# A change to a kernel

A Trainium2 kernel in Tile for eight cores. Each change is traced through the code before it is run; then its result is given, and at the end why.

## The inputs

From the reference program:

~~~python
D_MODEL = 1024
BATCH = 1
SEQ = 1024
DEPTH = 2
RET_HEADS = 4
RET_DK = 128
RET_DV = 256
RET_CHUNK = 128
RET_QK_W = RET_HEADS * RET_DK
RET_V_W = RET_HEADS * RET_DV
DN_HEADS = 8
DN_DK = 128
DN_DV = 128
DN_CHUNK = 64
DN_QK_W = DN_HEADS * DN_DK
DN_V_W = DN_HEADS * DN_DV
CONV_K = 4
CONV_W = 2 * DN_QK_W + DN_V_W
ROPE_BASE = 10000.0
EPS = 1e-6
SPLITS = (RET_QK_W, RET_QK_W, RET_V_W, RET_V_W,
          DN_QK_W, DN_QK_W, DN_V_W, DN_V_W, DN_HEADS, DN_HEADS,
          D_MODEL, D_MODEL)
IN_W = sum(SPLITS)
kernel_name = "hybrid_retention_gated_deltanet_parallel"
_drawn_inputs = setup_float32
def setup_float32(seed: int = 0) -> dict:
    key = jax.random.key(0)
    ks = jax.random.split(key, 12)
    f32 = jnp.float32
    x = jax.random.normal(ks[0], (BATCH, SEQ, D_MODEL), f32)
    norm_gain = 1.0 + 0.02 * jax.random.normal(ks[1], (DEPTH, D_MODEL), f32)
    w_in = jax.random.normal(ks[2], (DEPTH, D_MODEL, IN_W), f32) * D_MODEL ** -0.5
    conv_w = jax.random.normal(ks[3], (DEPTH, CONV_K, CONV_W), f32) * CONV_K ** -0.5
    a_log = jnp.log(jax.random.uniform(ks[4], (DEPTH, DN_HEADS), f32, 1.0, 16.0))
    dt = jnp.exp(jax.random.uniform(ks[5], (DEPTH, DN_HEADS), f32, np.log(1e-3), np.log(1e-1)))
    dt_bias = dt + jnp.log(-jnp.expm1(-dt))
    dn_norm_gain = 1.0 + 0.02 * jax.random.normal(ks[6], (DEPTH, DN_DV), f32)
    w_up_ret = jax.random.normal(ks[7], (DEPTH, RET_V_W, D_MODEL), f32) * RET_V_W ** -0.5
    w_up_dn = jax.random.normal(ks[8], (DEPTH, DN_V_W, D_MODEL), f32) * DN_V_W ** -0.5
    w_out = jax.random.normal(ks[9], (DEPTH, D_MODEL, D_MODEL), f32) * D_MODEL ** -0.5
    final_gain = 1.0 + 0.02 * jax.random.normal(ks[10], (D_MODEL,), f32)
    return {"x": x, "norm_gain": norm_gain, "w_in": w_in, "conv_w": conv_w, "a_log": a_log,
            "dt_bias": dt_bias, "dn_norm_gain": dn_norm_gain, "w_up_ret": w_up_ret,
            "w_up_dn": w_up_dn, "w_out": w_out, "final_gain": final_gain}
def setup_float32(seed=0):
    import zlib
    import numpy as np
    out = dict(_drawn_inputs(seed))
    spreads = {}
    factors = {'dn_norm_gain': 6.295, 'final_gain': 2.92}
    for name, (base, spread) in spreads.items():
        noise = np.random.default_rng([zlib.crc32(name.encode()), seed]).standard_normal(out[name].shape)
        drawn = base * np.exp(spread * noise) if base else spread * noise
        out[name] = __import__('jax').numpy.asarray(drawn.astype(out[name].dtype))
    for name, factor in factors.items():
        out[name] = (out[name] * factor).astype(out[name].dtype)
    return out
def setup_inputs():
    return {k: jnp.asarray(v).astype(jnp.bfloat16) for k, v in setup_float32(0).items()}
~~~

## The kernel

This version passes the check below. Parts that the changes do not touch are left out, as marked.

~~~python
import numpy as np
import ml_dtypes
import concourse.bass as bass
from concourse import mybir
BF = mybir.dt.bfloat16
F32 = mybir.dt.float32
ACT = mybir.ActivationFunctionType
ALU = mybir.AluOpType
AX = mybir.AxisListType
NWB = 8
P = 128
NCH = 8
D = 1024
EPS = 1e-6
GROUP = [list(range(8))]
def input_shard_spec():
    return {"x": (None, ("core_a", "core_b", "hbm"), None)}
def _tables():
    bf = ml_dtypes.bfloat16
    half = 64
    inv = np.power(10000.0, -np.arange(half, dtype=np.float64) / half)
    pos = np.arange(1024, dtype=np.float64)
    ang = inv[:, None] * pos[None, :]
    cos = np.concatenate([np.cos(ang)] * 2, 0)
    sin = np.concatenate([np.sin(ang)] * 2, 0)
    rope = np.concatenate([cos, sin], 1).astype(bf)
    eye = np.eye(P)
    rot = np.zeros((P, P))
    for m in range(64):
        rot[m + 64, m] = -1.0
        rot[m, m + 64] = 1.0
    idx = np.arange(P)
    triu = (idx[:, None] <= idx[None, :]).astype(np.float64)
    maskneg = np.where(idx[:, None] <= idx[None, :], 0.0, -30000.0)
    lv = []
    for m in (1, 2, 4, 8, 16, 32, 64):
        bi, bj = idx[:, None] // m, idx[None, :] // m
        full = np.where((bi == bj + 1) & (bi % 2 == 1), -1.0, 0.0)
        lv.append(full.reshape(P, 64 // m, 2, m)[:, :, 0, :].reshape(P, 64))
    consts = np.concatenate([eye, rot, triu, maskneg, np.ones((P, P)), -eye] + lv, 1).astype(bf)
    ret = []
    for c in range(8):
        h = c // 2
        lg = np.log1p(-np.power(2.0, -5.0 - h))
        mr = np.where(idx[:, None] <= idx[None, :], np.exp(-(idx[:, None] + 1.0) * lg), 0.0) * (P ** -0.5)
        kd = np.exp((P - 1 - idx) * lg) * (P ** -0.5)
        gd = np.full(P, np.exp(P * lg))
        qd = np.exp((idx + 1.0) * lg)
        ret.append(np.concatenate([mr, kd[:, None], gd[:, None], qd[:, None]], 1))
    return rope, consts, np.concatenate(ret, 0).astype(np.float32), triu.astype(np.float32)
def kernel(tc, ins, outs):
    nc = tc.nc
    V, S, G, T = nc.vector, nc.scalar, nc.gpsimd, nc.tensor
    rope_np, const_np, ret_np, triu_np = _tables()
    rope_d = nc.inline_tensor(rope_np, name="ropetab")
    const_d = nc.inline_tensor(const_np, name="consttab")
    ret_d = nc.inline_tensor(ret_np, name="rettab")
    triu_d = nc.inline_tensor(triu_np, name="triutab")
    pid = nc.sync.partition_id()
    w_in = ins["w_in"]
    from contextlib import ExitStack
    with ExitStack() as es:
        cp = es.enter_context(tc.sbuf_pool(name="const", bufs=1))
        wp = es.enter_context(tc.sbuf_pool(name="wts", bufs=1))
        ap = es.enter_context(tc.sbuf_pool(name="act", bufs=1))
        sp = es.enter_context(tc.sbuf_pool(name="small", bufs=2))
        pp = es.enter_context(tc.psum_pool(name="ps", bufs=1))
        def big():
            return pp.tile([P, 512], F32, tag="big", bufs=3, name="big")
        def inv():
            return pp.tile([P, 4, P], F32, tag="inv", bufs=3, name="inv")
        def misc(shape=None, dt=F32):
            return pp.tile(shape or [P, 512], dt, tag="misc", bufs=2, name="misc")
        xres = cp.tile([P, D], F32, name="xres")
        xb = ap.tile([P, D], BF, tag="sqq", name="xb")
        nc.sync.dma_start(out=xb[:], in_=ins["x"][0, :, :])
        cst = cp.tile([P, 6 * P + 7 * 64], BF, name="cst")
        nc.sync.dma_start(out=cst[:], in_=const_d[:, :])
        ident = cst[:, 0:P]
        rotm = cst[:, P:2 * P]
        triu = cst[:, 2 * P:3 * P]
        maskneg = cst[:, 3 * P:4 * P]
# ... lines 83 to 85 left out
        neghalf = cp.tile([P, 8], F32, name="neghalf")
        V.memset(neghalf[:], -0.5)
        warm = cp.tile([P, 1], F32, name="warm")
        S.activation(out=warm[:], in_=neghalf[:, 0:1], func=ACT.Exp)
        def rsqrt(out, in_, n):
            return G.tensor_tensor(out=out, in0=in_, in1=neghalf[:, 0:n], op=ALU.pow)
        DEPS = {"after": None}
        def dma(out, in_):
            i = nc.sync.dma_start(out=out, in_=in_)
            if DEPS["after"] is not None:
                tc.add_manual_dep(i.ins, DEPS["after"].name,
                                  mybir.DependencyInfo(mybir.DependencyClass.Sync, mybir.DependencyReason.DATA),
                                  reason="queue behind the gather")
            return i
        def colslice(l, off, n, dyn):
            return w_in[l, :, bass.ds(dyn + off, n)].rearrange("(kt p) c -> p kt c", p=P)
        def bc(src_1d, n, name, tag):
            t = sp.tile([P, n], BF, tag=tag, bufs=1, name=name)
            dma(t[:], src_1d.partition_broadcast(P))
            return t
        gains = []
        W = []
        def load_weights(l):
            w = {}
            w["gn"] = bc(ins["norm_gain"][l, :], D, "gn", "gn")
            w["ba"] = wp.tile([P, 8, 2], BF, tag="wba", name="wba")
            nc.sync.dma_start(out=w["ba"][:, :, 0:1], in_=colslice(l, 7168, 1, pid))
            nc.sync.dma_start(out=w["ba"][:, :, 1:2], in_=colslice(l, 7176, 1, pid))
            w["dn"] = wp.tile([P, 8, 384], BF, tag="wdn", name="wdn")
            nc.sync.dma_start(out=w["dn"][:, :, 0:P], in_=colslice(l, 4096, P, pid * P))
            sc = sp.tile([P, 2], BF, tag="sc", name="sc")
            nc.sync.dma_start(out=sc[:, 0:1], in_=ins["a_log"][l, bass.ds(pid, 1)].partition_broadcast(P))
            nc.sync.dma_start(out=sc[:, 1:2], in_=ins["dt_bias"][l, bass.ds(pid, 1)].partition_broadcast(P))
            w["sc"] = sc
            cw = sp.tile([P, 3, 4], BF, tag="cw", name="cw")
            for i, off in enumerate((1024, 0, 2048)):
                nc.sync.dma_start(out=cw[:, i, :], in_=ins["conv_w"][l, :, bass.ds(pid * P + off, P)].rearrange("t c -> c t"))
            w["cw"] = cw
            return w
        def load_weights1(l, w):
            for i, off in ((1, 3072), (2, 5120)):
                dma(w["dn"][:, :, i * P:(i + 1) * P], colslice(l, off, P, pid * P))
            if l == 0:
                dma(rope_t[:], rope_d[:, :])
                dma(rt[:], ret_d[bass.ds(pid * P, P), :])
            w["rt"] = wp.tile([P, 8, 384], BF, tag="wrt", name="wrt")
            dma(w["rt"][:, :, 0:P], colslice(l, 0, P, (pid >> 1) * P))
            dma(w["rt"][:, :, P:2 * P], colslice(l, 512, P, (pid >> 1) * P))
            dma(w["rt"][:, :, 2 * P:3 * P], colslice(l, 1024, P, pid * P))
            w["dg"] = bc(ins["dn_norm_gain"][l, :], P, "dg", "dg")
        def wload(src, c, name):
            t = wp.tile([P, 8, 512], BF, tag="ww", bufs=NWB, name=name)
            dma(t[:], src[:, c * 512:(c + 1) * 512].rearrange("(kt p) c -> p kt c", p=P))
            return t
        def load_weights2(l, w, keys):
            srcs = {"rz": w_in[l, :, 2048:3072], "dz": w_in[l, :, 6144:7168],
                    "gr": w_in[l, :, 7184:8208], "gd": w_in[l, :, 8208:9232],
                    "ur": ins["w_up_ret"][l, :, :], "ud": ins["w_up_dn"][l, :, :],
                    "o": ins["w_out"][l, :, :]}
            for key in keys:
                w[key] = [wload(srcs[key], c, "w" + key) for c in range(2)]
        W.append(load_weights(0))
        rope_t = cp.tile([P, 2 * D], BF, name="rope")
        rt = cp.tile([P, P + 3], F32, name="rett")
        triuf = cp.tile([P, P], F32, name="triuf")
        onesf = cp.tile([P, P], F32, name="onesf")
        nc.sync.dma_start(out=triuf[:], in_=triu_d[:, :])
        PM = [[cp.tile([P, 4, P], BF, name=f"PM{m}_{q}") for q in range(2)] for m in range(6)]
        def norm_half(src, c, ss):
            junk = ap.tile([P, 512], BF, tag="junk", bufs=2, name="junk")
            sl = slice(c * 512, (c + 1) * 512)
            S.activation(out=junk[:], in_=src[:, sl], func=ACT.Square, scale=1.0 / 32, accum_out=ss[:, c:c + 1])
        def norm_fin(ss):
            m = sp.tile([P, 1], F32, tag="ms", name="ms")
            V.tensor_scalar(out=m[:], in0=ss[:, 0:1], scalar1=ss[:, 1:2], scalar2=EPS, op0=ALU.add, op1=ALU.add)
            r = sp.tile([P, 1], F32, tag="rs", name="rs")
            return r, rsqrt(r[:], m[:], 1)
        def transpose8(src, dst, eng):
            ps = misc([P, 8, P], BF)
            for i in range(8):
                T.transpose(ps[:, i, :], src(i), ident)
            if eng is S:
                S.copy(dst, ps[:])
            else:
                V.tensor_copy(dst, ps[:])
        for l in range(2):
            w = W[l]
            if l == 0:
                ss = sp.tile([P, 2], F32, tag="ss", name="ss")
                for c in range(2):
                    norm_half(xb, c, ss)
            r, rpow = norm_fin(ss)
            xsrc = xb if l == 0 else xres
            hT = []
            hA = []
            for c in range(2):
                h = ap.tile([P, 512], BF, tag="h", bufs=2, name="h")
                hlast = V.scalar_tensor_tensor(out=h[:], in0=xsrc[:, c * 512:(c + 1) * 512], scalar=r[:, 0:1],
                                       in1=w["gn"][:, c * 512:(c + 1) * 512], op0=ALU.mult, op1=ALU.mult)
                ht = ap.tile([P, 4, P], BF, tag=f"hT{c}", name="hT")
                ps = misc([P, 4, P], BF)
                for i in range(4):
                    T.transpose(ps[:, i, :], h[:, i * P:(i + 1) * P], ident)
                hcopy = (S.copy if c == 0 else V.tensor_copy)(ht[:], ps[:])
                if c == 0:
                    hcopy0 = hcopy
                hT.append(ht)
                ha = ap.tile([P, 8, 4, P], BF, tag=f"hA{c}", name="hA")
                with tc.collective(replica_groups=GROUP, shared_outs=[ha[:]], sems=1, stream=f"ag{c}") as cc:
                    (rs_,) = cc.sems
                    inc = cc.remote_dma_broadcast_einops(ha[:], ht[:], remote_sem=rs_, repeat="R p k t -> S p R k t")
                    cc.wait_inc(rs_, inc, acquire=[ha[:]])
                hA.append(ha)
            DEPS["after"] = hcopy.ins
            if l == 0:
                load_weights1(0, W[0])
                load_weights2(0, W[0], ("rz", "dz", "gr", "gd", "ur", "ud", "o"))
                with tc.issue_after(hcopy.ins):
                    V.memset(onesf[:], 1.0)
                    V.tensor_copy(xres[:], xb[:])
                with tc.issue_after(rpow.ins):
                    for m in range(6):
                        for q in range(2):
# ... lines 209 to 212 left out
            DEPS["after"] = None
            def hcol(n, kt):
                return hA[kt // 4][:, n, kt % 4, :]
            def hrow(hf, kt):
                return hA[kt // 4][:, 4 * hf:4 * hf + 4, kt % 4, :]
            def tokproj(wt):
                ps = big()
                for kt in range(8):
                    T.matmul(ps[:], lhsT=hT[kt // 4][:, kt % 4, :], rhs=wt[:, kt, :], start=(kt == 0), stop=(kt == 7))
                return ps
            zs = ap.tile([P, 2, D], BF, tag="zs", name="zs")
            tg = ap.tile([P, 2, D], BF, tag="tg", name="tg")
            def token_z():
                for i, key in enumerate(("rz", "dz")):
                    for c in range(2):
                        ps = tokproj(w[key][c])
                        tz = ap.tile([P, 512], BF, tag="th", bufs=2, name="tz")
                        S.activation(out=tz[:], in_=ps[:], func=ACT.Tanh, scale=0.5)
                        V.scalar_tensor_tensor(out=zs[:, i, c * 512:(c + 1) * 512], in0=tz[:], scalar=1.0, in1=ps[:],
                                               op0=ALU.add, op1=ALU.mult)
                G.tensor_tensor(out=zs[:, 1, :].rearrange("p (a b) -> p a b", a=8), in0=zs[:, 1, :].rearrange("p (a b) -> p a b", a=8),
                                in1=w["dg"][:].unsqueeze(1).to_broadcast([P, 8, P]), op=ALU.mult)
            def token_g(which):
                for i in which:
                    for c in range(2):
                        ps = tokproj(w[("gr", "gd")[i]][c])
                        S.activation(out=tg[:, i, c * 512:(c + 1) * 512], in_=ps[:], func=ACT.Tanh, scale=0.5)
# ... lines 240 to 245 left out
            dg = ap.tile([P, 3, 4, P], BF, tag="diag", name="diag")
            cwf = sp.tile([P, 3, 4], F32, tag="cwf", name="cwf")
# ... lines 248 to 251 left out
            nega = sp.tile([P, 1], F32, tag="nega", name="nega")
            S.activation(out=nega[:], in_=w["sc"][:, 0:1], func=ACT.Exp)
            V.tensor_scalar(out=nega[:], in0=nega[:], scalar1=-1.0, scalar2=None, op0=ALU.mult)
            dtb = sp.tile([P, 1], F32, tag="dtb", name="dtb")
            V.tensor_copy(dtb[:], w["sc"][:, 1:2])
# ... lines 257 to 262 left out
            s2 = sp.tile([P, 2, 8], F32, tag="s2", name="s2")
            V.tensor_scalar(out=s2[:, 0, :], in0=pba[:, :, 0], scalar1=-1.0, scalar2=None, op0=ALU.mult)
            V.tensor_scalar(out=s2[:, 1, :], in0=pba[:, :, 1], scalar1=dtb[:, 0:1], scalar2=None, op0=ALU.add)
            ab = sp.tile([P, 2, 8], F32, tag="ab", name="ab")
# ... lines 267 to 269 left out
            spl = sp.tile([P, 2, 8], F32, tag="spl", name="spl")
            V.scalar_tensor_tensor(out=spl[:], in0=s2[:], scalar=0.0, in1=ab[:], op0=ALU.max, op1=ALU.add)
            lnb = sp.tile([P, 8], BF, tag="lnb", name="lnb")
            V.tensor_scalar(out=lnb[:], in0=spl[:, 0, :], scalar1=-1.0, scalar2=None, op0=ALU.mult)
            beta = sp.tile([P, 8], F32, tag="beta", name="beta")
            S.activation(out=beta[:], in_=spl[:, 0, :], func=ACT.Exp, scale=-1.0)
            g = sp.tile([P, 8], F32, tag="g", name="g")
            V.tensor_scalar(out=g[:], in0=spl[:, 1, :], scalar1=nega[:, 0:1], scalar2=None, op0=ALU.mult)
            gh = sp.tile([P, 2, 8], BF, tag="gh", name="gh")
# ... lines 279 to 283 left out
            gcs = sp.tile([P, 2, 8], F32, tag="gcs", name="gcs")
            V.tensor_copy(gcs[:], pgc[:])
            e1 = sp.tile([P, 8], F32, tag="e1", name="e1")
            S.activation(out=e1[:], in_=gcs[:, 0, :], func=ACT.Exp)
            V.scalar_tensor_tensor(out=e1[:], in0=e1[:], scalar=-1.0, in1=beta[:], op0=ALU.mult, op1=ALU.mult)
            e2 = sp.tile([P, 8], F32, tag="e2", name="e2")
            V.tensor_tensor(out=e2[:], in0=gcs[:, 1, :], in1=gcs[:, 0, :], op=ALU.subtract)
            S.activation(out=e2[:], in_=e2[:], func=ACT.Exp)
            e3 = sp.tile([P, 8], F32, tag="e3", name="e3")
            S.activation(out=e3[:], in_=gcs[:, 1, :], func=ACT.Exp)
            hb = sp.tile([P, 8], F32, tag="hb", name="hb")
            V.tensor_scalar(out=hb[:], in0=beta[:], scalar1=0.5, scalar2=None, op0=ALU.mult)
            EB = ap.tile([P, 8, P], BF, tag="EB", name="EB")
            DD = ap.tile([P, 8, P], BF, tag="DD", name="DD")
            DL = ap.tile([P, 8, P], BF, tag="DL", name="DL")
            ngc = sp.tile([P, 8], F32, tag="ngc", name="ngc")
# ... lines 300 to 318 left out
            raw = ap.tile([P, 3, D + 4], BF, tag="raw", name="raw")
            V.memset(raw[:, :, 0:3], 0.0)
            k2 = ap.tile([P, 8, P], BF, tag="k2", name="k2")
            v2 = ap.tile([P, 8, P], BF, tag="v2", name="v2")
            qT = ap.tile([P, D], BF, tag="qT", name="qT")
            def dn_proj(i):
                for hf in range(2):
                    ps = big()
                    for kt in range(8):
                        T.matmul(ps[:], lhsT=w["dn"][:, kt, i * P:(i + 1) * P],
                                 rhs=hrow(hf, kt), start=(kt == 0), stop=(kt == 7))
                    if hf == 0:
                        S.copy(raw[:, i, 3:3 + 512], ps[:])
                    else:
                        V.tensor_copy(raw[:, i, 3 + 512:3 + 1024], ps[:])
            def dn_conv(i, hf):
# ... lines 335 to 347 left out
                th = ap.tile([P, 512], BF, tag="th", bufs=2, name="th")
# ... lines 349 to 353 left out
            kT = ap.tile([P, 8, P], BF, tag="kT", name="kT")
            LT = ap.tile([P, 8, P], BF, tag="LT", name="LT")
            sq = ap.tile([P, 8, P], BF, tag="sqq", name="sq")
            kss = sp.tile([P, 8], F32, tag="kss", name="kss")
            rk = sp.tile([P, 8], F32, tag="rk", name="rk")
# ... lines 359 to 376 left out
            X = [ap.tile([P, 4, P], BF, tag=f"X{q}", name="X") for q in range(2)]
            Y = [ap.tile([P, 4, P], BF, tag=f"Y{q}", name="Y") for q in range(2)]
# ... lines 379 to 382 left out
            def half(t, m, odd):
                return t[:].rearrange("p n (b two m) -> p n b two m", two=2, m=m)[:, :, :, odd, :]
            for lv in range(7):
# ... lines 386 to 388 left out
                for q in range(2):
# ... lines 390 to 393 left out
                    if last:
                        pm = ap.tile([P, 4, 64], BF, tag=f"PL{q}", name="PL")
# ... lines 396 to 419 left out
            AK = ap.tile([P, 8, 2, P], BF, tag="AK", name="AK")
# ... lines 421 to 426 left out
            kbe = ap.tile([P, 8, P], BF, tag="kbe", name="kbe")
# ... lines 428 to 430 left out
            QA = ap.tile([P, 8, 2, P], BF, tag="QI", name="QA")
            V.tensor_tensor(out=QA[:, :, 0, :], in0=qT[:].rearrange("p (n t) -> p n t", n=8), in1=EB[:], op=ALU.mult)
            sqq = ap.tile([P, D], BF, tag="sqq", name="sqq")
# ... lines 434 to 437 left out
            cq = sp.tile([P, 8], F32, tag="cq", name="cq")
# ... lines 439 to 445 left out
            MN = ap.tile([P, 8, 2, P], BF, tag="MN", name="MN")
# ... lines 447 to 460 left out
            ods = ap.tile([P, 8, P], BF, tag="k2", name="ods")
            oss = sp.tile([P, 8], F32, tag="oss", name="oss")
            ofs = sp.tile([P, 8], F32, tag="ofs", name="ofs")
            Sp = None
            for n in range(8):
                if n < 7:
                    pS = inv()[:, 0, :]
                    T.matmul(pS, lhsT=MN[:, n, 1, :], rhs=bv[:, n, :], start=True, stop=(n == 0))
                    if n:
                        T.matmul(pS, lhsT=QA[:, n, 1, :], rhs=Sp[:], start=False, stop=True)
                    Sn = ap.tile([P, P], BF, tag="Sst", bufs=2, name="Sst")
                    if n:
                        V.scalar_tensor_tensor(out=Sn[:], in0=Sp[:], scalar=e3[:, n:n + 1], in1=pS, op0=ALU.mult, op1=ALU.add)
                    else:
                        V.tensor_copy(Sn[:], pS)
                po = misc([P, P])
                T.matmul(po[:], lhsT=MN[:, n, 0, :], rhs=bv[:, n, :], start=True, stop=(n == 0))
                if n:
                    T.matmul(po[:], lhsT=QA[:, n, 0, :], rhs=Sp[:], start=False, stop=True)
                oj = ap.tile([P, P], BF, tag="oj", bufs=2, name="oj")
                S.activation(out=oj[:], in_=po[:], func=ACT.Square, accum_out=oss[:, n:n + 1])
                V.tensor_scalar(out=ofs[:, n:n + 1], in0=oss[:, n:n + 1], scalar1=4.0 / P, scalar2=cq[:, n:n + 1],
                                op0=ALU.mult, op1=ALU.add)
                rsqrt(ofs[:, n:n + 1], ofs[:, n:n + 1], 1)
                S.mul(ods[:, n, :], po[:], ofs[:, n:n + 1])
                Sp = Sn
            od = ap.tile([P, 8, P], BF, tag="qT", name="od")
            with tc.collective(replica_groups=GROUP, shared_outs=[od[:]], sems=1, stream="ad") as cc:
                (rs_,) = cc.sems
                inc = cc.remote_dma_broadcast_einops(od[:], ods[:], remote_sem=rs_, rearrange="R P S F -> S P R F")
                cc.wait_inc(rs_, inc, acquire=[od[:]])
            rqk = ap.tile([P, 2, D], BF, tag="raw", name="rqk")
            qkT = ap.tile([P, 2, D], BF, tag="qkT", name="qkT")
            for i in range(2):
                for hf in range(2):
                    sl = slice(hf * 512, (hf + 1) * 512)
                    ps = big()
                    for kt in range(8):
                        T.matmul(ps[:], lhsT=w["rt"][:, kt, i * P:(i + 1) * P],
                                 rhs=hrow(hf, kt), start=(kt == 0), stop=(kt == 7))
                    S.copy(rqk[:, i, sl], ps[:])
                    ps2 = big()
                    T.matmul(ps2[:], lhsT=rotm, rhs=rqk[:, i, sl], start=True, stop=True)
                    ta = ap.tile([P, 512], BF, tag="ta", bufs=2, name="ta")
                    G.tensor_tensor(out=ta[:], in0=rqk[:, i, sl], in1=rope_t[:, hf * 512:(hf + 1) * 512], op=ALU.mult)
                    tb = ap.tile([P, 512], BF, tag="tb", bufs=2, name="tb")
                    V.tensor_tensor(out=tb[:], in0=ps2[:], in1=rope_t[:, D + hf * 512:D + (hf + 1) * 512], op=ALU.mult)
                    G.tensor_tensor(out=qkT[:, i, sl], in0=ta[:], in1=tb[:], op=ALU.add)
            rv = ap.tile([P, 8, P], BF, tag="diag", name="rv")
            for q in range(2):
                ps = big()
                for j in range(4):
                    n = 4 * q + j
                    for kt in range(8):
                        T.matmul(ps[:, j * P:(j + 1) * P], lhsT=hcol(n, kt), rhs=w["rt"][:, kt, 2 * P:3 * P],
                                 start=(kt == 0), stop=(kt == 7))
                S.copy(rv[:, 4 * q:4 * q + 4, :].rearrange("p a b -> p (a b)"), ps[:])
            rkd = ap.tile([P, 8, P], BF, tag="EB", name="rkd")
            ps = pp.tile([P, 8, P], BF, tag="big", bufs=3, name="pk")
            for n in range(8):
                T.transpose(ps[:, n, :], qkT[:, 1, n * P:(n + 1) * P], ident)
            S.mul(rkd[:], ps[:], rt[:, P:P + 1])
            sc = ap.tile([P, 8, P], BF, tag="DL", name="rsc")
            for q in range(2):
                ps = big()
                for j in range(4):
                    n = 4 * q + j
                    T.matmul(ps[:, j * P:(j + 1) * P], lhsT=qkT[:, 1, n * P:(n + 1) * P], rhs=qkT[:, 0, n * P:(n + 1) * P],
                             start=True, stop=True)
                V.tensor_tensor(out=sc[:, 4 * q:4 * q + 4, :], in0=ps[:].rearrange("p (a b) -> p a b", a=4),
                                in1=rt[:, 0:P].unsqueeze(1).to_broadcast([P, 4, P]), op=ALU.mult)
            ors = ap.tile([P, 8, 70], F32, tag="ors", name="ors")
            orsb = ors[:].bitcast(BF)
            R = ap.tile([P, 7, P], BF, tag="R", name="R")
            for q in range(2):
                pk = big()[:].rearrange("p (a b) -> p a b", a=4)
                for j in range(4):
                    n = 4 * q + j
                    if n < 7:
                        T.matmul(pk[:, j, :], lhsT=rkd[:, n, :], rhs=rv[:, n, :], start=True, stop=True)
                for j in range(4):
                    n = 4 * q + j
                    if n == 0:
                        V.tensor_copy(R[:, 0, :], pk[:, 0, :])
                    elif n < 7:
                        V.scalar_tensor_tensor(out=R[:, n, :], in0=R[:, n - 1, :], scalar=rt[:, P + 1:P + 2], in1=pk[:, j, :],
                                               op0=ALU.mult, op1=ALU.add)
            for q in range(2):
                po = big()[:].rearrange("p (a b) -> p a b", a=4)
                for j in range(4):
                    n = 4 * q + j
                    T.matmul(po[:, j, :], lhsT=sc[:, n, :], rhs=rv[:, n, :], start=True, stop=(n == 0))
                    if n:
                        T.matmul(po[:, j, :], lhsT=qkT[:, 0, n * P:(n + 1) * P], rhs=R[:, n - 1, :], start=False, stop=True)
                S.mul(orsb[:, 4 * q:4 * q + 4, 0:P], po, rt[:, P + 2:P + 3])
                for j in range(4):
                    n = 4 * q + j
                    V.bn_stats(out=ors[:, n, 64:70], in_=orsb[:, n, 0:P])
            orr = ap.tile([P, 8, 70], F32, tag="orr", name="orr")
            with tc.collective(replica_groups=GROUP, shared_outs=[orr[:]], sems=1, stream="ar") as cc:
                (rs_,) = cc.sems
                inc = cc.remote_dma_broadcast_einops(orr[:], ors[:], remote_sem=rs_, rearrange="R P S F -> S P R F")
                cc.wait_inc(rs_, inc, acquire=[orr[:]])
            orrb = orr[:].bitcast(BF)
            if l == 0:
                token_z()
            token_g((0, 1))
            if l == 0:
                W.append(load_weights(1))
                load_weights1(1, W[1])
                load_weights2(1, W[1], ("rz", "dz"))
            mv = sp.tile([P, 4, 2], F32, tag="mv", name="mv")
            for hh in range(4):
                V.bn_aggr(out=mv[:, hh, :], in_=orr[:, 2 * hh:2 * hh + 2, 64:70])
            rr = sp.tile([P, 4], F32, tag="rr", name="rr")
            V.tensor_scalar(out=rr[:], in0=mv[:, :, 1], scalar1=EPS, scalar2=4.0, op0=ALU.add, op1=ALU.mult)
            rsqrt(rr[:], rr[:], 4)
            og = [ap.tile([P, 8, P], BF, tag="kbe", name="ogr"), ap.tile([P, 8, P], BF, tag="kT", name="ogd")]
            for hh in range(4):
                V.tensor_scalar(out=og[0][:, 2 * hh:2 * hh + 2, :], in0=orrb[:, 2 * hh:2 * hh + 2, 0:P],
                                scalar1=mv[:, hh, 0:1], scalar2=rr[:, hh:hh + 1], op0=ALU.subtract, op1=ALU.mult)
            V.tensor_tensor(out=og[0][:], in0=og[0][:], in1=zs[:, 0, :].rearrange("p (a b) -> p a b", a=8), op=ALU.mult)
            yr = ap.tile([P, D], BF, tag="DL", name="yr")
            yb = ap.tile([P, D], BF, tag="DD", name="yb")
            def up(i, key, hook):
                gT = []
                for c in range(2):
                    if i == 0:
                        ps = pp.tile([P, 4, P], BF, tag="big", bufs=3, name="pg")
                    else:
                        ps = misc([P, 4, P], BF)
                    for a in range(4):
                        T.transpose(ps[:, a, :], og[i][:, 4 * c + a, :], ident)
                    t = ap.tile([P, 4, P], BF, tag=f"ogT{c}", name="ogT")
                    S.copy(t[:], ps[:])
                    gT.append(t)
                for c in range(2):
                    ps = big()
                    for kt in range(8):
                        T.matmul(ps[:], lhsT=gT[kt // 4][:, kt % 4, :], rhs=w[key][c][:, kt, :], start=(kt == 0), stop=(kt == 7))
                    hook(c, ps)
            def hook_r(c, ps):
                sl = slice(c * 512, (c + 1) * 512)
                V.scalar_tensor_tensor(out=yr[:, sl], in0=tg[:, 0, sl], scalar=1.0, in1=ps[:], op0=ALU.add, op1=ALU.mult)
            up(0, "ur", hook_r)
            for c in range(2):
                V.tensor_tensor(out=og[1][:, 4 * c:4 * c + 4, :], in0=od[:, 4 * c:4 * c + 4, :],
                                in1=zs[:, 1, c * 512:(c + 1) * 512].rearrange("p (a b) -> p a b", a=4), op=ALU.mult)
            yT = []
            def hook_d(c, ps):
                sl = slice(c * 512, (c + 1) * 512)
                V.scalar_tensor_tensor(out=yb[:, sl], in0=tg[:, 1, sl], scalar=1.0, in1=ps[:], op0=ALU.add, op1=ALU.mult)
                V.tensor_tensor(out=yb[:, sl], in0=yb[:, sl], in1=yr[:, sl], op=ALU.add)
                pt = misc([P, 4, P], BF)
                for a in range(4):
                    T.transpose(pt[:, a, :], yb[:, (4 * c + a) * P:(4 * c + a + 1) * P], ident)
                t = ap.tile([P, 4, P], BF, tag=f"PL{c}", name="yT")
                S.copy(t[:], pt[:])
                yT.append(t)
            up(1, "ud", hook_d)
            pso = [big(), big()]
            ss = sp.tile([P, 2], F32, tag="ss", name="ss")
            if l == 1:
                fgain = bc(ins["final_gain"][:], D, "gn", "fg")
            for g4 in range(4):
                c = g4 % 2
                for kt in range(4 * (g4 // 2), 4 * (g4 // 2) + 4):
                    T.matmul(pso[c][:], lhsT=yT[kt // 4][:, kt % 4, :], rhs=w["o"][c][:, kt, :], start=(kt == 0), stop=(kt == 7))
            for c in range(2):
                sl = slice(c * 512, (c + 1) * 512)
                V.scalar_tensor_tensor(out=xres[:, sl], in0=pso[c][:], scalar=0.5, in1=xres[:, sl], op0=ALU.mult, op1=ALU.add)
                norm_half(xres, c, ss)
        r, _ = norm_fin(ss)
        for c in range(2):
            sl = slice(c * 512, (c + 1) * 512)
            hf_ = ap.tile([P, 512], BF, tag="h", bufs=2, name="hf")
            V.scalar_tensor_tensor(out=hf_[:], in0=xres[:, sl], scalar=r[:, 0:1], in1=fgain[:, sl], op0=ALU.mult, op1=ALU.mult)
            fA = ap.tile([P, 8, 512], BF, tag=f"hA{c}", name="fA")
            with tc.collective(replica_groups=GROUP, shared_outs=[fA[:]], sems=1, stream=f"fin{c}") as cc:
                (rs_,) = cc.sems
                inc = cc.remote_dma_broadcast_einops(fA[:], hf_[:], remote_sem=rs_, repeat="R p f -> S p R f")
                cc.wait_inc(rs_, inc, acquire=[fA[:]])
            nc.sync.dma_start(out=outs[0][0, :, sl].rearrange("(r p) f -> p r f", r=8), in_=fA[:])
~~~

## The check

Each version is built for the chip and then run in the instruction-level simulator with its race detector on. The run must end, and the outputs must be finite and agree with the reference within bounds. A version can fail by a data race, a semaphore race, a deadlock, NaN or inf, wrong values, a read of memory that it has not written, or a refusal by the build. The simulator fills memory that was never written with NaN and refuses most reads of bytes that still belong to an earlier tile. Tile gives a tile its slot at its first write; tiles of one tag take their slots in the order in which the code first writes them, while other ready work may be reordered; a deadlock over slots is found when the kernel is built.

## Change 1, to the kernel above

~~~diff
--- before.py
+++ after.py
@@ -45,8 +45,9 @@
         mr = np.where(idx[:, None] <= idx[None, :], np.exp(-(idx[:, None] + 1.0) * lg), 0.0) * (P ** -0.5)
         kd = np.exp((P - 1 - idx) * lg) * (P ** -0.5)
         gd = np.full(P, np.exp(P * lg))
-        qd = np.exp((idx + 1.0) * lg)
-        ret.append(np.concatenate([mr, kd[:, None], gd[:, None], qd[:, None]], 1))
+        eq = 4 * EPS * np.exp(-2 * (idx + 1.0) * lg)
+        fl = [np.full(P, (c % 2) * np.exp(n * P * lg)) for n in range(4)]
+        ret.append(np.concatenate([mr] + [v[:, None] for v in [kd, gd, eq] + fl], 1))
     return rope, consts, np.concatenate(ret, 0).astype(np.float32), triu.astype(np.float32)
 def kernel(tc, ins, outs):
     nc = tc.nc
@@ -57,6 +58,9 @@
     ret_d = nc.inline_tensor(ret_np, name="rettab")
     triu_d = nc.inline_tensor(triu_np, name="triutab")
     pid = nc.sync.partition_id()
+    pt4 = (nc.tensor.partition_id() & 1) * 4
+    pidv = nc.vector.partition_id()
+    pv6, pv4 = pidv & 6, (pidv & 4) * 64
     w_in = ins["w_in"]
     from contextlib import ExitStack
     with ExitStack() as es:
@@ -126,12 +130,13 @@
             for i, off in ((1, 3072), (2, 5120)):
                 dma(w["dn"][:, :, i * P:(i + 1) * P], colslice(l, off, P, pid * P))
             if l == 0:
-                dma(rope_t[:], rope_d[:, :])
+                for i in range(2):
+                    dma(rope_t[:, i * 512:(i + 1) * 512], rope_d[:, bass.ds((pid & 1) * 512 + i * D, 512)])
                 dma(rt[:], ret_d[bass.ds(pid * P, P), :])
-            w["rt"] = wp.tile([P, 8, 384], BF, tag="wrt", name="wrt")
+            w["rt"] = wp.tile([P, 8, 512], BF, tag="wrt", name="wrt")
+            dma(w["rt"][:, :, P:2 * P], colslice(l, 512, P, (pid >> 1) * P))
             dma(w["rt"][:, :, 0:P], colslice(l, 0, P, (pid >> 1) * P))
-            dma(w["rt"][:, :, P:2 * P], colslice(l, 512, P, (pid >> 1) * P))
-            dma(w["rt"][:, :, 2 * P:3 * P], colslice(l, 1024, P, pid * P))
+            dma(w["rt"][:, :, 2 * P:4 * P], colslice(l, 1024, 256, (pid >> 1) * 256))
             w["dg"] = bc(ins["dn_norm_gain"][l, :], P, "dg", "dg")
         def wload(src, c, name):
             t = wp.tile([P, 8, 512], BF, tag="ww", bufs=NWB, name=name)
@@ -145,14 +150,14 @@
             for key in keys:
                 w[key] = [wload(srcs[key], c, "w" + key) for c in range(2)]
         W.append(load_weights(0))
-        rope_t = cp.tile([P, 2 * D], BF, name="rope")
-        rt = cp.tile([P, P + 3], F32, name="rett")
+        rope_t = cp.tile([P, D], BF, name="rope")
+        rt = cp.tile([P, P + 7], F32, name="rett")
         triuf = cp.tile([P, P], F32, name="triuf")
         onesf = cp.tile([P, P], F32, name="onesf")
         nc.sync.dma_start(out=triuf[:], in_=triu_d[:, :])
         PM = [[cp.tile([P, 4, P], BF, name=f"PM{m}_{q}") for q in range(2)] for m in range(6)]
         def norm_half(src, c, ss):
-            junk = ap.tile([P, 512], BF, tag="junk", bufs=2, name="junk")
+            junk = ap.tile([P, 512], BF, tag="ta", bufs=2, name="junk")
             sl = slice(c * 512, (c + 1) * 512)
             S.activation(out=junk[:], in_=src[:, sl], func=ACT.Square, scale=1.0 / 32, accum_out=ss[:, c:c + 1])
         def norm_fin(ss):
@@ -179,7 +184,7 @@
             hT = []
             hA = []
             for c in range(2):
-                h = ap.tile([P, 512], BF, tag="h", bufs=2, name="h")
+                h = ap.tile([P, 512], BF, tag="tb", bufs=2, name="h")
                 hlast = V.scalar_tensor_tensor(out=h[:], in0=xsrc[:, c * 512:(c + 1) * 512], scalar=r[:, 0:1],
                                        in1=w["gn"][:, c * 512:(c + 1) * 512], op0=ALU.mult, op1=ALU.mult)
                 ht = ap.tile([P, 4, P], BF, tag=f"hT{c}", name="hT")
@@ -489,97 +494,109 @@
                 (rs_,) = cc.sems
                 inc = cc.remote_dma_broadcast_einops(od[:], ods[:], remote_sem=rs_, rearrange="R P S F -> S P R F")
                 cc.wait_inc(rs_, inc, acquire=[od[:]])
-            rqk = ap.tile([P, 2, D], BF, tag="raw", name="rqk")
-            qkT = ap.tile([P, 2, D], BF, tag="qkT", name="qkT")
-            for i in range(2):
-                for hf in range(2):
-                    sl = slice(hf * 512, (hf + 1) * 512)
-                    ps = big()
-                    for kt in range(8):
-                        T.matmul(ps[:], lhsT=w["rt"][:, kt, i * P:(i + 1) * P],
-                                 rhs=hrow(hf, kt), start=(kt == 0), stop=(kt == 7))
-                    S.copy(rqk[:, i, sl], ps[:])
-                    ps2 = big()
-                    T.matmul(ps2[:], lhsT=rotm, rhs=rqk[:, i, sl], start=True, stop=True)
-                    ta = ap.tile([P, 512], BF, tag="ta", bufs=2, name="ta")
-                    G.tensor_tensor(out=ta[:], in0=rqk[:, i, sl], in1=rope_t[:, hf * 512:(hf + 1) * 512], op=ALU.mult)
-                    tb = ap.tile([P, 512], BF, tag="tb", bufs=2, name="tb")
-                    V.tensor_tensor(out=tb[:], in0=ps2[:], in1=rope_t[:, D + hf * 512:D + (hf + 1) * 512], op=ALU.mult)
-                    G.tensor_tensor(out=qkT[:, i, sl], in0=ta[:], in1=tb[:], op=ALU.add)
-            rv = ap.tile([P, 8, P], BF, tag="diag", name="rv")
+            rqk = ap.tile([P, 2, 512], BF, tag="rqk", name="rqk")
+            qkT = ap.tile([P, 2, 512], BF, tag="qkT", name="qkT")
+            for i in (1, 0):
+                ps = big()
+                for kt in range(8):
+                    T.matmul(ps[:], lhsT=w["rt"][:, kt, i * P:(i + 1) * P],
+                             rhs=hA[kt // 4][:, bass.ds(pt4, 4), kt % 4, :], start=(kt == 0), stop=(kt == 7))
+                S.copy(rqk[:, i, :], ps[:])
+                ps2 = big()
+                T.matmul(ps2[:], lhsT=rotm, rhs=rqk[:, i, :], start=True, stop=True)
+                ta = ap.tile([P, 512], BF, tag="ta", bufs=2, name="ta")
+                G.tensor_tensor(out=ta[:], in0=rqk[:, i, :], in1=rope_t[:, 0:512], op=ALU.mult)
+                tb = ap.tile([P, 512], BF, tag="tb", bufs=2, name="tb")
+                V.tensor_tensor(out=tb[:], in0=ps2[:], in1=rope_t[:, 512:1024], op=ALU.mult)
+                V.tensor_tensor(out=qkT[:, i, :], in0=ta[:], in1=tb[:], op=ALU.add)
+            rv = ap.tile([P, 4, 256], BF, tag="diag", name="rv")
             for q in range(2):
                 ps = big()
-                for j in range(4):
-                    n = 4 * q + j
+                for j in range(2):
                     for kt in range(8):
-                        T.matmul(ps[:, j * P:(j + 1) * P], lhsT=hcol(n, kt), rhs=w["rt"][:, kt, 2 * P:3 * P],
-                                 start=(kt == 0), stop=(kt == 7))
-                S.copy(rv[:, 4 * q:4 * q + 4, :].rearrange("p a b -> p (a b)"), ps[:])
-            rkd = ap.tile([P, 8, P], BF, tag="EB", name="rkd")
-            ps = pp.tile([P, 8, P], BF, tag="big", bufs=3, name="pk")
-            for n in range(8):
+                        T.matmul(ps[:, j * 256:(j + 1) * 256],
+                                 lhsT=hA[kt // 4][:, bass.ds(pt4 + (2 * q + j), 1), kt % 4, :].rearrange("p a b -> p (a b)"),
+                                 rhs=w["rt"][:, kt, 2 * P:4 * P], start=(kt == 0), stop=(kt == 7))
+                S.copy(rv[:, 2 * q:2 * q + 2, :].rearrange("p a b -> p (a b)"), ps[:])
+            rkd = ap.tile([P, 4, P], BF, tag="EB", name="rkd")
+            ps = pp.tile([P, 4, P], BF, tag="big", bufs=3, name="pk")
+            for n in range(4):
                 T.transpose(ps[:, n, :], qkT[:, 1, n * P:(n + 1) * P], ident)
             S.mul(rkd[:], ps[:], rt[:, P:P + 1])
-            sc = ap.tile([P, 8, P], BF, tag="DL", name="rsc")
+            L = ap.tile([P, 4, 256], BF, tag="L", name="L")
             for q in range(2):
-                ps = big()
-                for j in range(4):
-                    n = 4 * q + j
-                    T.matmul(ps[:, j * P:(j + 1) * P], lhsT=qkT[:, 1, n * P:(n + 1) * P], rhs=qkT[:, 0, n * P:(n + 1) * P],
-                             start=True, stop=True)
-                V.tensor_tensor(out=sc[:, 4 * q:4 * q + 4, :], in0=ps[:].rearrange("p (a b) -> p a b", a=4),
-                                in1=rt[:, 0:P].unsqueeze(1).to_broadcast([P, 4, P]), op=ALU.mult)
-            ors = ap.tile([P, 8, 70], F32, tag="ors", name="ors")
-            orsb = ors[:].bitcast(BF)
-            R = ap.tile([P, 7, P], BF, tag="R", name="R")
+                pk = big()[:].rearrange("p (a b) -> p a b", a=2)
+                for j in range(2):
+                    n = 2 * q + j
+                    T.matmul(pk[:, j, :], lhsT=rkd[:, n, :], rhs=rv[:, n, :], start=True, stop=True)
+                for j in range(2):
+                    n = 2 * q + j
+                    if n == 0:
+                        V.tensor_copy(L[:, 0, :], pk[:, 0, :])
+                    else:
+                        V.scalar_tensor_tensor(out=L[:, n, :], in0=L[:, n - 1, :], scalar=rt[:, P + 1:P + 2], in1=pk[:, j, :],
+                                               op0=ALU.mult, op1=ALU.add)
+            every = ap.tile([P, 8, 256], BF, tag="ors", name="every")
+            with tc.collective(replica_groups=GROUP, shared_outs=[every[:]], sems=1, stream="st") as cc:
+                (rs_,) = cc.sems
+                inc = cc.remote_dma_broadcast_einops(every[:], L[:, 3, :], remote_sem=rs_, repeat="R p f -> S p R f")
+                cc.wait_inc(rs_, inc, acquire=[every[:]])
+            sc = ap.tile([P, 4, P], BF, tag="DL", name="rsc")
+            ps = big()
+            for n in range(4):
+                T.matmul(ps[:, n * P:(n + 1) * P], lhsT=qkT[:, 1, n * P:(n + 1) * P], rhs=qkT[:, 0, n * P:(n + 1) * P],
+                         start=True, stop=True)
+            V.tensor_tensor(out=sc[:], in0=ps[:].rearrange("p (a b) -> p a b", a=4),
+                            in1=rt[:, 0:P].unsqueeze(1).to_broadcast([P, 4, P]), op=ALU.mult)
+            if l == 0:
+                token_z()
+            else:
+                token_g((0,))
+            R = ap.tile([P, 4, 256], BF, tag="R", name="R")
+            Sin = every[:, bass.ds(pv6, 1), :].rearrange("p a b -> p (a b)")
+            for n in range(4):
+                if n == 0:
+                    V.tensor_scalar(out=R[:, 0, :], in0=Sin, scalar1=rt[:, P + 3:P + 4], scalar2=None, op0=ALU.mult)
+                else:
+                    V.scalar_tensor_tensor(out=R[:, n, :], in0=Sin, scalar=rt[:, P + 3 + n:P + 4 + n], in1=L[:, n - 1, :],
+                                           op0=ALU.mult, op1=ALU.add)
+            ors = ap.tile([P, 8, 256], BF, tag="ors", name="ors")
+            st6 = sp.tile([P, 4, 6], F32, tag="st6", name="st6")
+            mv = sp.tile([P, 4, 2], F32, tag="mv", name="mv")
+            rr = sp.tile([P, 4], F32, tag="rr", name="rr")
             for q in range(2):
-                pk = big()[:].rearrange("p (a b) -> p a b", a=4)
-                for j in range(4):
-                    n = 4 * q + j
-                    if n < 7:
-                        T.matmul(pk[:, j, :], lhsT=rkd[:, n, :], rhs=rv[:, n, :], start=True, stop=True)
-                for j in range(4):
-                    n = 4 * q + j
-                    if n == 0:
-                        V.tensor_copy(R[:, 0, :], pk[:, 0, :])
-                    elif n < 7:
-                        V.scalar_tensor_tensor(out=R[:, n, :], in0=R[:, n - 1, :], scalar=rt[:, P + 1:P + 2], in1=pk[:, j, :],
-                                               op0=ALU.mult, op1=ALU.add)
-            for q in range(2):
-                po = big()[:].rearrange("p (a b) -> p a b", a=4)
-                for j in range(4):
-                    n = 4 * q + j
-                    T.matmul(po[:, j, :], lhsT=sc[:, n, :], rhs=rv[:, n, :], start=True, stop=(n == 0))
-                    if n:
-                        T.matmul(po[:, j, :], lhsT=qkT[:, 0, n * P:(n + 1) * P], rhs=R[:, n - 1, :], start=False, stop=True)
-                S.mul(orsb[:, 4 * q:4 * q + 4, 0:P], po, rt[:, P + 2:P + 3])
-                for j in range(4):
-                    n = 4 * q + j
-                    V.bn_stats(out=ors[:, n, 64:70], in_=orsb[:, n, 0:P])
-            orr = ap.tile([P, 8, 70], F32, tag="orr", name="orr")
+                po = big()[:].rearrange("p (a b) -> p a b", a=2)
+                for j in range(2):
+                    n = 2 * q + j
+                    T.matmul(po[:, j, :], lhsT=qkT[:, 0, n * P:(n + 1) * P], rhs=R[:, n, :], start=True, stop=False)
+                    T.matmul(po[:, j, :], lhsT=sc[:, n, :], rhs=rv[:, n, :], start=False, stop=True)
+                    V.bn_stats(out=st6[:, n, :], in_=po[:, j, :])
+                    V.bn_aggr(out=mv[:, n, :], in_=st6[:, n, :])
+                s2_ = slice(2 * q, 2 * q + 2)
+                V.tensor_scalar(out=rr[:, s2_], in0=mv[:, s2_, 1], scalar1=4.0, scalar2=rt[:, P + 2:P + 3], op0=ALU.mult, op1=ALU.add)
+                rsqrt(rr[:, s2_], rr[:, s2_], 2)
+                for j in range(2):
+                    n = 2 * q + j
+                    V.tensor_scalar(out=ors[:, n, :], in0=po[:, j, :], scalar1=mv[:, n, 0:1], scalar2=rr[:, n:n + 1],
+                                    op0=ALU.subtract, op1=ALU.mult)
+                S.copy(ors[:, 4 + 2 * q:6 + 2 * q, :], ors[:, s2_, :])
+            orr = ap.tile([P, 8, 256], BF, tag="orr", name="orr")
             with tc.collective(replica_groups=GROUP, shared_outs=[orr[:]], sems=1, stream="ar") as cc:
                 (rs_,) = cc.sems
                 inc = cc.remote_dma_broadcast_einops(orr[:], ors[:], remote_sem=rs_, rearrange="R P S F -> S P R F")
                 cc.wait_inc(rs_, inc, acquire=[orr[:]])
-            orrb = orr[:].bitcast(BF)
             if l == 0:
-                token_z()
-            token_g((0, 1))
+                token_g((0, 1))
+            else:
+                token_g((1,))
             if l == 0:
                 W.append(load_weights(1))
                 load_weights1(1, W[1])
                 load_weights2(1, W[1], ("rz", "dz"))
-            mv = sp.tile([P, 4, 2], F32, tag="mv", name="mv")
-            for hh in range(4):
-                V.bn_aggr(out=mv[:, hh, :], in_=orr[:, 2 * hh:2 * hh + 2, 64:70])
-            rr = sp.tile([P, 4], F32, tag="rr", name="rr")
-            V.tensor_scalar(out=rr[:], in0=mv[:, :, 1], scalar1=EPS, scalar2=4.0, op0=ALU.add, op1=ALU.mult)
-            rsqrt(rr[:], rr[:], 4)
-            og = [ap.tile([P, 8, P], BF, tag="kbe", name="ogr"), ap.tile([P, 8, P], BF, tag="kT", name="ogd")]
-            for hh in range(4):
-                V.tensor_scalar(out=og[0][:, 2 * hh:2 * hh + 2, :], in0=orrb[:, 2 * hh:2 * hh + 2, 0:P],
-                                scalar1=mv[:, hh, 0:1], scalar2=rr[:, hh:hh + 1], op0=ALU.subtract, op1=ALU.mult)
-            V.tensor_tensor(out=og[0][:], in0=og[0][:], in1=zs[:, 0, :].rearrange("p (a b) -> p a b", a=8), op=ALU.mult)
+            og = [ap.tile([P, 8, P], BF, tag="ogr", name="ogr"), ap.tile([P, 8, P], BF, tag="kT", name="ogd")]
+            V.tensor_tensor(out=og[0][:].rearrange("p (h a) b -> p h (a b)", a=2),
+                            in0=orr[:].rearrange("p (h s) f -> p h (s f)", s=2)[:, :, bass.ds(pv4, 256)],
+                            in1=zs[:, 0, :].rearrange("p (h f) -> p h f", h=4), op=ALU.mult)
             yr = ap.tile([P, D], BF, tag="DL", name="yr")
             yb = ap.tile([P, D], BF, tag="DD", name="yb")
             def up(i, key, hook):
@@ -591,7 +608,7 @@
                         ps = misc([P, 4, P], BF)
                     for a in range(4):
                         T.transpose(ps[:, a, :], og[i][:, 4 * c + a, :], ident)
-                    t = ap.tile([P, 4, P], BF, tag=f"ogT{c}", name="ogT")
+                    t = ap.tile([P, 4, P], BF, tag=f"X{c}", name="ogT")
                     S.copy(t[:], ps[:])
                     gT.append(t)
                 for c in range(2):
@@ -633,7 +650,7 @@
         r, _ = norm_fin(ss)
         for c in range(2):
             sl = slice(c * 512, (c + 1) * 512)
-            hf_ = ap.tile([P, 512], BF, tag="h", bufs=2, name="hf")
+            hf_ = ap.tile([P, 512], BF, tag="tb", bufs=2, name="hf")
             V.scalar_tensor_tensor(out=hf_[:], in0=xres[:, sl], scalar=r[:, 0:1], in1=fgain[:, sl], op0=ALU.mult, op1=ALU.mult)
             fA = ap.tile([P, 8, 512], BF, tag=f"hA{c}", name="fA")
             with tc.collective(replica_groups=GROUP, shared_outs=[fA[:]], sems=1, stream=f"fin{c}") as cc:
~~~

### Trace

1. The diff in order.
- `_tables`: column `qd` is replaced by `eq`, four `fl` columns are added, and a row grows from 131 to 135 floats.
- New registers: `pt4` on TensorE, and `pv6`, `pv4` on VectorE.
- `load_weights1`: rope comes in as two dynamic slices. `wrt` grows from 384 to 512 columns and V now takes 256 columns of the head.
- `rope_t` is [P, D] and `rt` is [P, P+7].
- Tags: junk→`ta`, h/hf→`tb`, ogT→`X{c}`, ogr→`ogr`.
- Retention: each core does four chunks of the whole head. New tags are `rqk` and `L`. `every` shares tag `ors`, over the new stream `st`. `token_z`/`token_g` move.
- Normalisation now precedes the `ar` exchange. `ors` and `orr` become [P,8,256] BF, and `st6` is new.
- `og[0]` reads `orr` at `bass.ds(pv4, 256)`.

2. Table columns. `[mr] + [kd, gd, eq] + fl` puts kd at 128, gd at 129, eq at 130 and fl at 131..134. The reads are `rt[:, P:P+1]`, `P+1:P+2`, `P+2:P+3` and `P+3+n:P+4+n`, so n=3 takes 134:135, the last column. The DMA source row has 135 columns, the tile width.

3. Is dropping `qd` legal? The true output is qd·po, so (qd·po − qd·m)/sqrt(qd²·var+EPS) equals (po−m)/sqrt(var+EPS/qd²). With factor 4 inside the root this is 4·var + 4·EPS·exp(−2(t+1)lg). The code has `scalar1=4.0` then add `rt[:, P + 2:P + 3]`, which is `eq`. The old `EPS` add then mult by 4.0 agrees. For head 0, lg≈−0.0317, so exp(128·0.0317)≈58, harmless in bf16 and fp32.

4. Rope. The source is [128, 2048], cos then sin. An odd core with i=1 starts at 512+1024=1536 and ends at 2048, in bounds. `rope_t[:, 0:512]` is cos and `512:1024` is sin for the core's own tokens, matching both reads.

5. Weights. V columns start at 1024+(pid>>1)·256. Core 7 gives 1792..2048, just below rz at 2048. The matmuls read `w["rt"][:, kt, 2*P:4*P]`, 256 wide, all written by the one DMA. K and Q occupy P:2P and 0:P, still read by `i` as before.

6. Dynamic reads of hA. `pt4` is 0 or 4. `bass.ds(pt4, 4)` ends at 8 at most, and `pt4 + (2*q+j)` reaches 7. rhs is [P,4,128] for 512 outputs; lhsT becomes [P,128]. Partitions stay in dim 0, and the offset moves only along the free dimension. The registers belong to TensorE, the engine that uses them. `pv6` and `pv4` belong to VectorE, and both readers are V instructions. Their maxima are 6 and 256, and 256+256 is exactly the 512 of the merged axis.

7. State recurrence. Chunk 0: L[0]=pk. n=1: L[1]=gd·L[0]+kv, then n=2 and n=3 alike. L[3] is the four-chunk state with zero start. Core 2h sends it, and core 2h+1 reads `every` at (2h+1)&6=2h. Entry state for local chunk n is exp(nP·lg)·Sin+L[n−1]. For n=0 only fl[0]·Sin. On even cores fl=0, and Sin is their own finite L[3], so zero rather than NaN. Does a core receive its own broadcast? The gather into `ha` is read at all eight n with no local copy, so its layout `S p R` includes the sender. The new call has the form of `fin`: source [P,f], destination [P,8,f], 256 each.

8. The all-to-all. Core R's slot S goes to core S at index R. `ors` slots 0..3 hold local chunks 0..3, and `S.copy` repeats them at 4..7 (q=0: 0:2→4:6; q=1: 2:4→6:8). Core 5 needs chunk 5, which odd cores hold as local 1, in slot 5. Its `pv4`=(5&4)·64=256 picks s=1, the odd sender. Core 2 needs chunk 2: even senders' slot 2, `pv4`=0. Core 7: slot 7 is local 3, global 7. Heads come out h=0..3 with 256 values each, which fits `zs` as "p (h f)".

9. PSUM. In the rv loop, j=0 runs eight accumulations to its end before j=1 starts in the same bank. The `first_mm` of j=1 clears bits, not data, and j=0 is complete. In po, each j opens with `start=True, stop=False` and closes with the sc matmul before the next opens; no two groups are open together. `V.bn_stats` on po[:,0] may meet TensorE's j=1 write in the same bank. These are different engines on a Tile tile, so they are serialised by bank. VectorE may read fp32 PSUM, and each new V op has at most one PSUM tensor input. GpSimd's added operands, `rr[:, s2_]` and `neghalf[:, 0:2]`, are in SBUF.

10. bn_stats writes six values per n; `bn_aggr` reads that single group over 256 elements. Previously two groups of 128 gave the same statistics. `mv[:, n, :]` is written for both n before `mv[:, s2_, 1]` is read.

11. Could `every` and `ors` share one slot with harm? Their order is every, ors, then layer 1's every. Local `ors` is first written after the R ops have read `Sin`; R feeds po, which feeds ors, so no cycle arises. Can a fast peer write layer 1's `every` over layer 0's ors? The collective names `shared_outs=[every[:]]`, so peers wait for its ready signals, as with every reused receive tile. The same holds for the semaphore of `st`, which has its own stream. A peer sends layer 1's state only after layer 1's gathers, which need this core's data from after layer 0. The Trainium skill does not say more of these collectives.

12. Other tags. `ta`: junk ×2, ta ×2, junk ×2, all short-lived. `tb`: h ×2, tb ×2, and h dies after its transposes. `X{c}`: the inverse's X precedes `up`; gT of `up(0)` dies at its matmuls before `up(1)` copies need the slot. `DL`: DL, rsc, yr. `diag`: 2048 B within 3072 B. No holder needs a later tile of its own tag.

13. Weight slots. Layer 0 loads fourteen `ww` tiles into eight slots; `ur` waits for rz, which `token_z` frees. `token_z` now follows `st` and precedes `ar`, earlier than before, and `st` needs no `ww` tile. In layer 1 `token_g((0,))` moves up. Is gr loaded by then? No printed retention line loads it, so its load lies in lines left out before 460, ahead of the new place. Together the two calls cover i=0 and i=1, while `tg` is read only later.

14. Space, padded to 32 B per tile, printed tiles only. After: const 22496, wts 79904, act 100384, small 4608, in all 207392. Usable is about 208 KiB (212992), so about 5600 remain. Before it was 24544+77856+98464+4416 = 205280. Growth is 2112 B. Tiles in left-out lines may take more, so the total cannot be formed; this stays as the main residual risk.

15. Neighbours. V's final rope add reads ta from GpSimd and tb from V; Tile sets the waits, and all start at partition 0. The removed `orsb`, `orrb` and `hlast`-free paths leave no dangling reader in printed lines.

16. Weighing: values, indices, banks and slot order all close. The riskiest new access is `every[:, bass.ds(pv6, 1), :]` in a slot shared with `ors`, closed by `cc.wait_inc(rs_, inc, acquire=[every[:]])` and `shared_outs`. What remains is SBUF space and the builder's acceptance of register offsets. A pass is the forecast.

Verdict before the run: it passes the check (chance of passing: 80 in 100).

### Result

The version passed the check.

## Why change 1 passed

A near version was refused by the build:

~~~text
ValueError: Not enough space for pool "small" with 6.5 kb per partition, max_allocated=0 in MemoryType.SB. There was 3.8125 kb per partition left
Pool allocated at kernel.py:78
~~~

From that version to this one:

~~~diff
--- before.py
+++ after.py
@@ -158,5 +158,5 @@
         PM = [[cp.tile([P, 4, P], BF, name=f"PM{m}_{q}") for q in range(2)] for m in range(6)]
         def norm_half(src, c, ss):
-            junk = ap.tile([P, 512], BF, tag="junk", bufs=2, name="junk")
+            junk = ap.tile([P, 512], BF, tag="ta", bufs=2, name="junk")
             sl = slice(c * 512, (c + 1) * 512)
             S.activation(out=junk[:], in_=src[:, sl], func=ACT.Square, scale=1.0 / 32, accum_out=ss[:, c:c + 1])
@@ -185,5 +185,5 @@
             hA = []
             for c in range(2):
-                h = ap.tile([P, 512], BF, tag="h", bufs=2, name="h")
+                h = ap.tile([P, 512], BF, tag="tb", bufs=2, name="h")
                 hlast = V.scalar_tensor_tensor(out=h[:], in0=xsrc[:, c * 512:(c + 1) * 512], scalar=r[:, 0:1],
                                        in1=w["gn"][:, c * 512:(c + 1) * 512], op0=ALU.mult, op1=ALU.mult)
@@ -609,5 +609,5 @@
                     for a in range(4):
                         T.transpose(ps[:, a, :], og[i][:, 4 * c + a, :], ident)
-                    t = ap.tile([P, 4, P], BF, tag=f"ogT{c}", name="ogT")
+                    t = ap.tile([P, 4, P], BF, tag=f"X{c}", name="ogT")
                     S.copy(t[:], ps[:])
                     gT.append(t)
@@ -651,5 +651,5 @@
         for c in range(2):
             sl = slice(c * 512, (c + 1) * 512)
-            hf_ = ap.tile([P, 512], BF, tag="h", bufs=2, name="hf")
+            hf_ = ap.tile([P, 512], BF, tag="tb", bufs=2, name="hf")
             V.scalar_tensor_tensor(out=hf_[:], in0=xres[:, sl], scalar=r[:, 0:1], in1=fgain[:, sl], op0=ALU.mult, op1=ALU.mult)
             fA = ap.tile([P, 8, 512], BF, tag=f"hA{c}", name="fA")
~~~

The tightest place is SBUF space. The rule is the pool's: tiles of one `tag` share `bufs` slots sized to the largest. This version puts `junk` on `"ta"`, `h` and `hf_` on `"tb"`, and `ogT` on `f"X{c}"`, tags that already exist at 1024 B per slot. The near version kept `"junk"` (2048 B), `"h"` (2048 B) and `f"ogT{c}"` (2 x 1024 B), 6144 B more. Its message gives the rest: pool `"small"` needed 6.5 KiB = 6656 B and 3.8125 KiB = 3904 B was left, short by 2752 B. With 6144 B returned, 3392 B stays free. One merge (2048 B) would not suffice; any two would (not run). `hf_` has to move with `h`, or the tag `"h"` keeps its 2048 B.

The sharing delays nothing for ever: `junk` is only written as a by-product of the square, `h` ends at its transposes and `ogT` at its matmuls, after X's last use. The other sharing, `every` and `ors` on one tag, holds because `Sin` is read before `ors` is first written, and `acquire=[every[:]]` makes that read wait for the count.

On a chip. No chip run of this version is shown, and a pass in the simulator leaves that open.

The trace in hindsight. The forecast was right. Step 14 named the close question, space, but left it open; step 12 showed the merged tags free in turn. Its sums recount: 22496 + 79904 + 100384 + 4608 = 207392, 5600 below 212992, growth 2112. It never tied the merges to the 6144 B they return. The message sets `small` at 6656 B, 2048 above the printed 4608, and its 3904 B left is 160 B less than 212992 would leave after the printed tiles in the other pools (10208 - 6144 = 4064). So the true margin is 5600 - 2048 - 160 = 3392 B; that settles the space doubt.

Step 3's "≈58" is right as the largest 1/qd, the factor by which the unscaled output can grow, but it is not the growth of `eq`, whose exponent carries a factor 2: `eq` grows by exp(256·0.0317), about 3390, giving about 0.0135. The step is incomplete there, and its conclusion stands. Step 13 on `gr` rested on left-out lines; step 11 on ready signals rested on an assumption about the collective. The pass settles both for the simulator only.

To carry over. When a change adds tiles near the SBUF limit, count what each merged tag gives back against what the new tags take, include every later user of the old tag, and check that no more of the sharers are live at once than the tag has `bufs` slots.
